# A change to a kernel

A Trainium2 kernel in raw Bass. Each change is traced through the code before it is run; then its result is given, and at the end why.

## The inputs

From the reference program:

~~~python
D_MODEL = 1024
BATCH = 1
SEQ = 512
DEPTH = 2
MEM_LEN = 256
EPS = 1e-6
SSM_HEADS = 16
SSM_HEAD_DIM = 64
D_SSM = SSM_HEADS * SSM_HEAD_DIM
SSM_GROUPS = 4
SSM_STATE = 128
SSM_CONV = 4
SSM_CHUNK = 128
CONV_CH = D_SSM + 2 * SSM_GROUPS * SSM_STATE
MLA_HEADS = 16
QK_NOPE = 64
QK_ROPE = 32
V_DIM = 64
Q_LORA = 384
KV_LORA = 256
D_ATTN = MLA_HEADS * V_DIM
ROPE_THETA = 10000.0
Q_BLOCK = 128
D_MIX = D_SSM + D_ATTN
_O1 = D_SSM
_O2 = _O1 + CONV_CH
_O3 = _O2 + SSM_HEADS
_O4 = _O3 + Q_LORA
_O5 = _O4 + KV_LORA
D_IN = _O5 + QK_ROPE
IN_SPLITS = (_O1, _O2, _O3, _O4, _O5)
MEM_HEADS = 4
MEM_HEAD_DIM = D_MODEL // MEM_HEADS
D_FF = 2816
FFN_CONV = 3
CTX_LEN = 256
GRID_W = 64
N_MIXERS = 3
HEAD_DIM = 64
N_HEADS = D_MODEL // HEAD_DIM
N_KV_HEADS = max(1, N_HEADS // 4)
NA_WIN_H = 8
NA_WIN_W = 16
NA_QCOLS = 16
NA_KCOLS = NA_QCOLS + NA_WIN_W
SWA_RADIUS = 128
D_FF_2 = ((8 * D_MODEL // 3 + 127) // 128) * 128
CONV_W = 3
RMS_EPS = 1e-6
NEG_INF = -1e30
def setup_inputs(seed=0):
    out = dict(first_inputs(seed))
    for name, value in second_inputs(seed + 1).items():
        if name != "x":
            out[name + "_2"] = value
    return out
def setup_inputs(seed=0):
    import zlib
    import numpy as np
    out = dict(_drawn_inputs(seed))
    spreads = {}
    factors = {'ssm_norm': 3.758,
     'q_norm': 4.401,
     'attn_out_norm': 3.351,
     'norm_mem_q': 8.0,
     'norm_mem_kv': 8.0,
     'norm_ffn': 3.464,
     'ffn_conv_b': 3.363,
     'g_attn_2': 8.0,
     'g_ffn_2': 6.501,
     'na_g_q_2': 8.0,
     'na_g_k_2': 8.0,
     'na_rpb_2': 6.698,
     'swa_g_q_2': 8.0,
     'swa_g_k_2': 8.0,
     'swa_sink_2': 8.0,
     'ffn_conv_b_2': 6.983}
    for name, (base, spread) in spreads.items():
        noise = np.random.default_rng([zlib.crc32(name.encode()), seed]).standard_normal(out[name].shape)
        drawn = base * np.exp(spread * noise) if base else spread * noise
        out[name] = jnp.asarray(drawn.astype(out[name].dtype))
    for name, factor in factors.items():
        out[name] = (out[name] * factor).astype(out[name].dtype)
    return out
~~~

## The kernel

This version passes the check below. Parts that the changes do not touch are left out, as marked.

~~~python
from contextlib import ExitStack
import numpy as np
import concourse.bass as bass
from concourse import mybir
F32 = mybir.dt.float32
F32R = mybir.dt.float32r
I32 = mybir.dt.int32
ALU = mybir.AluOpType
ACT = mybir.ActivationFunctionType
AX = mybir.AxisListType
P = 128
SEQ, CTX, DM = 512, 256, 1024
LAYERS = 2
KD = DM // P
QB = SEQ // P
EPS = 1e-6
SSM_HEADS, SSM_DIM, GROUPS, STATE = 16, 64, 4, 128
PER_GROUP = SSM_HEADS // GROUPS
XBC = (SSM_HEADS * SSM_DIM + 2 * GROUPS * STATE) // P
TAPS = 4
NOPE, ROPE, VD = 64, 32, 64
QL, KVL = 384 // P, 256 // P
MLA_HEADS, PAIRS = 16, 8
MEM = 256
MEM_HEADS = 4
FF = 2816 // P
FTAPS = 3
HEADS, HD, KV_HEADS = 16, 64, 4
# ... lines 29 to 69 left out
    at, tile, split, chunk = {}, 0, 0, 0
# ... lines 71 to 79 left out
    at, n = {}, 0
    def add(name, k):
        nonlocal n
        at[name] = n
# ... lines 84 to 100 left out
def build(nc, a_stream, a_x, a_mem, a_ctx, a_pos, a_cols, a_const, a_bias, a_mod, a_out):
    L, n_tiles = place_linears()
    COL, n_cols = columns()
    with ExitStack() as stack:
# ... lines 105 to 154 left out
        ps = stack.enter_context(nc.psum_tensor("ps", [P, 8, 512], F32))
        psf = ps[:, :, :].rearrange("p b n -> p (b n)")
        def cut(at, *shape, of=arena):
            n = int(np.prod(shape))
            assert at + n <= ARENA
            v = of[:, at:at + n]
            return v if len(shape) == 1 else v.rearrange(
                "p (" + " ".join("abc"[:len(shape)]) + ") -> p " + " ".join("abc"[:len(shape)]),
                **{k: s for k, s in zip("abc", shape)})
        def cut_parts(at, *shape):
            return cut(at, *shape, of=arena_parts)
        def K(name):
            return const[:, CONST_AT[name]:CONST_AT[name] + P]
        def col(key, i=0):
            return cols[:, bass.ds(COL[key] + i, 1)] if not isinstance(i, int) else cols[:, COL[key] + i:COL[key] + i + 1]
        ident, ones = K("ident"), K("ones")
        xbc = cut(0, XBC, SEQ)
        z = cut(8192, KD, SEQ)
        w_high, w_rest = cut_parts(18432, 2, TILE), cut_parts(20480, 2, TILE)
        small = cut(12288, SMALL, SEQ)
        qT = cut(15872, 4, SEQ)
        kT = cut(17920, 4, SEQ)
# ... lines 177 to 185 stand in the diff
            return spare[k // 4][0:16, k % 4, :]
        cbm = spare[0]
        btok = hc[:, 0:6, :].rearrange("p a b -> p (a b)").rearrange("p (g c n) -> p g c n", g=GROUPS, c=3)
        ecs, mdec = sq, conv
        cs_h = [prob[:, 0, 0:512], prob[:, 1, 0:512], probT[:, 0, 0:512], probT[:, 1, 0:512]]
        mod_tile = [spare[0][:, 0:2, :], spare[0][:, 2:4, :], sq[:, 0:2, :], sq[:, 2:4, :]]
        mod_acc = [ps[:, 5 + v, :] for v in range(2)]
        mod_whole = [spare[1][:, v, :] for v in range(2)]
        m_in = cut(14336, KD, MEM)
        m_h, m_rest = cut_parts(16384, KD, MEM), cut_parts(12288, KD, MEM)
        m_q = cut(4096, KD, SEQ)
        m_k = cut(8192, KD, MEM)
        m_v = cut(10240, 2, DM)
        glu = cut(0, FF, SEQ)
# ... lines 200 to 212 left out
        q2 = cut(0, KD, SEQ)
        k2 = cut(4096, KD, SEQ + CTX)
        v2 = cut(10240, 6, DM)
        v2_swa = cut(7168, 6, KV_HEADS * HD)
        qc2 = cut(16384, KD, CTX)
        v2_shifted = nc.alloc_sbuf_tensor_at("v2_shifted", [P, 3, DM], F32, offset=place["rstd"])
        na_prob = [quarters[:, 2 * s:2 * s + 2, :].rearrange("p a b -> p (a b)") for s in range(2)]
        na_probT = [cut(20480 + 1024 * s, 1024) for s in range(2)]
        swa_prob = [cut(8704 + 1024 * s, 1024) for s in range(2)]
        swa_probT = [cut(11264 + 1024 * s, 1024) for s in range(3)]
        bias_of = [t[:, :, :].rearrange("p a b -> p (a b)").rearrange("p (a b k) -> p a b k", a=2, b=QB) for t in (sq, conv)]
        S = {}
        for name in ("mem_in", "pos_in", "cols_in", "const_in", "tables_in", "ctx_in", "stored", "tile_used", "lin_free",
                     "sq_ready", "sq_added", "norm_mm", "mixed", "squared_gain", "final_done", "turned_sum", "spread", "var_ready", "std_ready", "newton", "rstd_ready", "normed", "modded",
                     "conv_base", "conv_tap", "xbc_ready", "silu_ready", "glu_ready",
# ... lines 228 to 235 stand in the diff
            S[name] = sem(name)
        landed = [sem(f"landed{i}") for i in range(RING)]
        bias_in = [sem(f"bias_in{i}") for i in range(2)]
        mod_landed = [sem(f"mod_landed{i}") for i in range(MOD_TILES)]
        x_in = [sem(f"x_in{k}") for k in range(KD)]
        def wait(eng, name, value):
            if not isinstance(value, int) or value > 0:
                eng.wait_ge(S[name] if isinstance(name, str) else name, value)
        def repeat(eng, count, body, tail=False, head=1):
            for i in range(head if count > 2 else 1):
# ... lines 246 to 254 left out
        class Norm:
            def __init__(self, n_chunks, width, features, exact=False, bank=4, pooled=False, tail=1, halves=True, turned=None, columns=1, slots=conv):
# ... lines 257 to 264 left out
                self.turned = turned
# ... lines 266 to 291 left out
        def pre_high_act(act, pre, ready, chunks):
            for k in chunks:
                for name, value in ready(k):
                    wait(act, name, value)
                act.activation(pre.high[k], x[:, k, :], ACT.Identity, scale=pre.gain_of(k)).then_inc(S["pre_high"], 1)
        def pre_rest_dve(dve, pre, chunks):
            for k in chunks:
                dve.wait_ge(S["pre_high"], pre.at + k + 1)
                dve.scalar_tensor_tensor(out=pre.rest[k], in0=x[:, k, :], scalar=pre.gain_of(k), in1=pre.high[k].bitcast(F32),
                                         op0=ALU.mult, op1=ALU.subtract).then_inc(S["pre_rest"], 1)
        def pre_scale_dve(dve, pre, lin, nm, to, name):
            dve.tensor_copy(rstd[:, :], nm.rows()).then_inc(S["pre_rows"], 1)
            dve.wait_ge(S["pre_rows"], pre.at // KD + 1)
# ... lines 305 to 307 left out
        def squares_act(act, nm, src, ready, chunks=None, before={}):
            for k in chunks or range(nm.n):
                if k in before:
                    before[k]()
                if k == 0:
                    wait(act, "norm_mm", nm.mm0)
                for name, value in ready(k):
                    wait(act, name, value)
                if k >= 4 and nm.adds:
                    act.wait_ge(S["sq_added"], nm.add0 + max(1, k - 4))
                elif k >= 4:
                    act.wait_ge(S["norm_mm"], nm.mm0 + k - 3)
                act.activation(sq[:, k % 4, :nm.w], src(k), ACT.Square).then_inc(S["sq_ready"], 1)
        def squares_pool(pool, nm, chunks=None):
# ... lines 322 to 329 left out
        def norm_pe(pe, nm, only=None):
            wait(pe, "std_ready", nm.i)
            wait(pe, "var_ready", nm.exact0)
            parts = [(std[:, :nm.w], "sq_added", nm.add0 + nm.adds)] if nm.adds else []
            parts += [(sq[:, k % 4, :nm.w], "sq_ready", nm.sq0 + k + 1) for k in range(nm.adds + bool(nm.adds), nm.n)]
            for n, (part, name, value) in enumerate(parts):
                if only and n not in only:
                    continue
                pe.wait_ge(S[name], value)
                if nm.turned is None:
                    mm = pe.matmul(ps[:, nm.bank, :nm.w], ones, part, start=n == 0, stop=n == len(parts) - 1)
                else:
                    c = nm.columns
                    weights = ones[:, 0:1] if c == 1 else pair_of_ones[:, n, :]
                    for t in range(nm.w // P):
                        at = (n * 4 + t) * c
                        mm = pe.matmul(ps[:, nm.bank, at:at + c], part[:, t * P:(t + 1) * P], weights, start=True, stop=True)
                mm.then_inc(S["norm_mm"], 1)
            assert len(parts) == nm.sums
# ... lines 349 to 360 left out
        def root_act(act, nm):
# ... lines 362 to 367 left out
            act.activation(root, total, ACT.Sqrt, bias=col("eps"), scale=1.0 / nm.features).then_inc(S["std_ready"], 1)
# ... lines 369 to 399 left out
        def scale_dve(dve, nm, src, gain_of, dst, chunks=None, ready=lambda k: ()):
            for k in chunks or range(nm.n):
                for name, value in ready(k):
                    wait(dve, name, value)
                dve.scalar_tensor_tensor(out=dst(k), in0=src(k), scalar=gain_of(k), in1=nm.rows(), op0=ALU.mult,
                                         op1=ALU.mult).then_inc(S["normed" if nm.counted else "final_done"], 1)
# ... lines 406 to 410 left out
        def split_dve(dve, nm, src, gain_of, high, rest, shift=None, moved=None, chunks=None, before=None, inverse=True):
# ... lines 412 to 414 left out
            def scale(k):
# ... lines 416 to 418 left out
            def leave(k):
                dve.wait_ge(S["half_ready"], nm.half0 + k + 1)
                to, top = rest(k), high(k).bitcast(F32)
                if moved:
                    ins = dve.tensor_tensor(to, moved(k), top, ALU.subtract)
                elif shift:
                    ins = dve.scalar_tensor_tensor(out=to, in0=slot(nm, k), scalar=shift(k), in1=top, op0=ALU.add,
                                                   op1=ALU.subtract)
                else:
                    ins = dve.tensor_tensor(to, slot(nm, k), top, ALU.subtract)
                ins.then_inc(S["rest_ready"], 1)
# ... lines 430 to 437 left out
        def high_act(act, nm, high, shift=None, moved=None, chunks=None):
            for k in chunks or range(nm.n):
                act.wait_ge(S["normed"], nm.normed0 + k + 1)
                to, of_ = high(k), slot(nm, k)
                if moved:
                    wait(act, "rest_ready", nm.half0 + k - 3)
                    act.activation(by_columns(moved(k), False), by_columns(of_, True), ACT.Identity, bias=shift(k))
                    act.activation(by_columns(to, False), by_columns(of_, True), ACT.Identity, bias=shift(k)).then_inc(S["half_ready"], 1)
                elif shift:
                    act.activation(to, of_, ACT.Identity, bias=shift(k)).then_inc(S["half_ready"], 1)
# ... lines 448 to 624 left out
        def linear_each(eng, lin, op, half=None, tail=False, head=1, ahead=0):
# ... lines 626 to 698 left out
        def heads_of(a):
            return slice(a * HD, (a + 1) * HD)
        def att_pe(pe, A, p, half, par, first, last, fill={}):
# ... lines 702 to 751 left out
        def att_dve(dve, A, p, half, par, first, last, then={}):
# ... lines 753 to 781 left out
        def att_act(act, A, p, half, par, first, last, then={}):
# ... lines 783 to 837 left out
        lat_high, lat_rest = lat_spaces[:QL + KVL], lat_spaces[QL + KVL:]
        mw_space = hc_parts[:, 0:6, :].rearrange("p a b -> p (a b)")
        SECTIONS = [(0, QL * P), (QL * P, 2 * QL * P), (2 * QL * P, (2 * QL + KVL) * P)]
        mw_high = [mw_space[:, 0:QL * P], mw_space[:, 2 * QL * P:3 * QL * P], rstd_parts[:, 0:KVL * P]]
        mw_rest = [mw_space[:, QL * P:2 * QL * P], mw_space[:, 3 * QL * P:4 * QL * P], rstd_parts[:, KVL * P:2 * KVL * P]]
# ... lines 843 to 913 left out
        def mla_pe(pe, l):
            units = mla_units(l)
            first = U_MLA[l]
            pe.wait_ge(S["normed"], N[l]["kv"].done)
# ... lines 918 to 922 left out
            pe.wait_ge(S["dt_d"], 15 * (l + 1))
# ... lines 924 to 1013 left out
        def mla_act(act, l):
            units = mla_units(l)
            lin = L["mla", l]
            def evac_k(p):
                par = p % 2
                if p >= FIRST_SPLIT:
                    act.wait_ge(S["k_proj"], l * (PAIRS - FIRST_SPLIT) + p - FIRST_SPLIT + 1)
# ... lines 1021 to 1031 left out
            def exps(un):
# ... lines 1033 to 1035 left out
                act.activation(un.prob, un.scores, ACT.Exp, bias=nmax[:, un.c], accum_out=psum_of[:, un.c]).then_inc(S["p_done"], 1)
            def copy(un):
# ... lines 1038 to 1040 left out
                act.activation(un.probT, un.turned, ACT.Copy).then_inc(S["pt_ready"], 1)
# ... lines 1042 to 1058 left out
        def mla_squares_pool(pool, nm, l):
# ... lines 1060 to 1069 left out
            for k in range(QL + KVL):
                pool.wait_ge(S["lat_high"], l * (QL + KVL) + k + 1)
                pool.tensor_tensor(lat_rest[k], small[:, k, :], lat_high[k].bitcast(F32), ALU.subtract).then_inc(S["lat_rest"], 1)
# ... lines 1073 to 1079 left out
        def rope_dve(dve):
# ... lines 1081 to 1085 left out
            def chain(ins):
                step[0] += 1
                ins.then_inc(S["ang"], 1)
# ... lines 1089 to 1118 left out
        def dt_act(act, l):
            a0, d0 = 9 * l, 15 * l
            def exponent():
# ... lines 1122 to 1126 left out
                act.activation(row_of(2), row_of(1), ACT.Exp, scale=-1.0).then_inc(S["dt_a"], 1)
                act.activation(decay_a[:, :], cols[r16, COL["a_log", l]:COL["a_log", l] + 1], ACT.Exp).then_inc(S["dt_a"], 1)
            def log():
                act.wait_ge(S["dt_d"], d0 + 1)
                act.activation(row_of(4), row_of(3), ACT.Ln).then_inc(S["dt_a"], 1)
            def ends():
                act.wait_ge(S["dt_d"], d0 + 14)
                for c in range(QB):
                    end = c * P + P - 1
                    act.activation(row_of(1)[:, c * P:(c + 1) * P], row_of(7)[:, c * P:(c + 1) * P], ACT.Exp, scale=-1.0,
                                   bias=row_of(7)[:, end:end + 1]).then_inc(S["dt_a"], 1)
            return exponent, log, ends
        def dt_dve(dve, l):
            a0, d0 = 9 * l, 15 * l
            def after(k, ins_of):
                wait(dve, "dt_d", d0 + k)
                ins_of().then_inc(S["dt_d"], 1)
# ... lines 1144 to 1150 left out
            after(4, lambda: dve.tensor_tensor(R(4), R(4), R(1), ALU.add))
            after(4, lambda: dve.reciprocal(R(6), R(5)))
            after(6, lambda: dve.tensor_tensor(R(4), R(4), R(2), ALU.mult))
            after(7, lambda: dve.tensor_tensor(R(4), R(4), R(6), ALU.mult))
            after(8, lambda: dve.scalar_tensor_tensor(out=R(0), in0=R(0), scalar=0.0, in1=R(4), op0=ALU.max, op1=ALU.add))
            after(9, lambda: dve.tensor_scalar(R(2), R(0), decay_a[:, 0:1], -1.0, ALU.mult, ALU.mult))
            for c in range(QB):
# ... lines 1158 to 1164 stand in the diff
                for c in range(QB):
                    at = (kind * QB + c) * 16
                    mm = pe.transpose(ps[:, 4, at:at + 16], row_of(row)[:, c * P:(c + 1) * P], ident[r16, 0:16])
            mm.then_inc(S["tcol"], 1)
        def tcol(kind, c, h0, hn):
            return tcols[:, kind, :].rearrange("p (c h) -> p c h", h=16)[:, c, h0:h0 + hn]
        CC = slice(0, QB)
        def ssd_pe(pe, l):
            pe.wait_ge(S["xbc_ready"], XBC * (l + 1))
            for j in range(KD):
                if j >= 2:
                    pe.wait_ge(S["xd_evac"], l * KD + j - 1)
                for c in range(QB):
                    mm = pe.transpose(ps[:, j % 2, c * P:(c + 1) * P], xbc[:, j, c * P:(c + 1) * P], ident)
                mm.then_inc(S["xs_t"], 1)
            pe.wait_ge(S["o_evac"], MLA_HEADS * (l + 1))
            for g in range(GROUPS):
                if g >= 2:
                    pe.wait_ge(S["b_evac"], l * GROUPS + g - 1)
                for c in range(QB - 1):
                    mm = pe.transpose(ps[:, 2 + g % 2, c * P:(c + 1) * P], xbc[:, KD + g, c * P:(c + 1) * P], ident)
                mm.then_inc(S["b_t"], 1)
            for g in range(GROUPS):
                if g >= 2:
                    pe.wait_ge(S["cb_evac"], l * GROUPS + g - 1)
                for c in range(QB):
# ... lines 1191 to 1235 stand in the diff
                act.activation(btok[:, g, :, :], ps[:, 2 + g % 2, 0:384].rearrange("p (c n) -> p c n", c=3), ACT.Copy)\
                   .then_inc(S["b_evac"], 1)
            root_act(act, N[l]["attn"])
            for g in range(GROUPS):
                at = l * SSM_HEADS + g * PER_GROUP
                if g > 0:
                    act.wait_ge(S["prev_step"], 5 * (l * GROUPS + g))
                for r in range(PER_GROUP):
# ... lines 1244 to 1258 stand in the diff
            attention_highs(act, l, GROUPS - 1)
        def attention_highs(act, l, g):
            for k in (2 * g, 2 * g + 1):
# ... lines 1262 to 1267 stand in the diff
            dve.wait_ge(S["dt_d"], 15 * (l + 1))
            for j in range(KD):
                dve.wait_ge(S["xs_t"], l * KD + j + 1)
                dve.tensor_tensor(xd[:, :, j * P:(j + 1) * P].rearrange("p c (h d) -> p c h d", h=2),
                                  ps[:, j % 2, :].rearrange("p (c h d) -> p c h d", c=QB, h=2),
                                  tcol(0, CC, 2 * j, 2).unsqueeze(3).to_broadcast([P, QB, 2, 64]), ALU.mult).then_inc(S["xd_evac"], 1)
            for g in range(GROUPS):
                dve.wait_ge(S["cb_done"], l * GROUPS + g + 1)
                dve.tensor_tensor(cbm[:, g, :].rearrange("p (c n) -> p c n", c=QB), ps[:, 4 + g % 2, :].rearrange("p (c n) -> p c n", c=QB),
                                  K("lower").unsqueeze(1).to_broadcast([P, QB, P]), ALU.mult).then_inc(S["cb_evac"], 1)
            for g in range(GROUPS):
# ... lines 1279 to 1316 stand in the diff
                for c in range(QB - 1):
                    ins = pool.tensor_tensor(xd2[:, c, :].rearrange("p (h d) -> p h d", h=4),
# ... lines 1319 to 1329 stand in the diff
                    act.wait_ge(S["xbc_ready"], l * XBC + i * 4 + (j - 3))
                act.activation(conv[:, j, :], ps[:, j, :], ACT.Identity, bias=col(("conv_b", l), m),
                               scale=col(("conv_w", l), m + (TAPS - 1) * XBC)).then_inc(S["conv_base"], 1)
                act.wait_ge(S["lin_free"], L["xbc", l].chunk0 + m + 1)
                act.activation(xbc[:, m, :], conv[:, j, :], ACT.Silu).then_inc(S["xbc_ready"], 1)
            linear_each(act, L["xbc", l], op, high)
        CB_FIRST = [l * (XBC + 2 * FF) for l in range(LAYERS)]
# ... lines 1337 to 1340 left out
        at = 0
        for l in range(LAYERS):
            TAPS_AT["xbc", l] = at
# ... lines 1344 to 1349 left out
        def taps_dve(dve, lin, base0, taps0, width, taps, then=None, half=None, head=1):
            inner = len(taps) - 1
            def op(i, j, m):
                dve.wait_ge(S["conv_base"], base0 + m + 1)
                for n, (w, shift) in enumerate(taps):
                    if n:
                        dve.wait_ge(S["conv_tap"], taps0 + m * inner + n)
                    if shift > 0:
                        to, of = conv[:, j, shift:width], ps[:, j, 0:width - shift]
                    else:
                        to, of = conv[:, j, 0:width + shift], ps[:, j, -shift:width]
# ... lines 1361 to 1366 left out
        def up_act(act, lin, key_w, key_b, base_tap, pair0, width, down, then=None, head=1, pre=None):
            def op(i, j, m):
                if pre and isinstance(i, int) and i == 0 and j < 2:
                    act.wait_ge(S["pre_scaled"], pre.scaled + j + 1)
                if not (isinstance(i, int) and i == 0):
                    act.wait_ge(S["glu_ready"], pair0 + i * 2 + (j // 2 - 1))
                act.activation(conv[:, j, :width], ps[:, j, :width], ACT.Identity, bias=col(key_b, m),
                               scale=col(key_w, m + base_tap * 2 * FF)).then_inc(S["conv_base"], 1)
# ... lines 1375 to 1403 left out
        D_AT, at = {}, 0
# ... lines 1405 to 1457 left out
        def down_dve(dve, key, to, width, gate=None, then={}, split=False):
            lin = L[key]
            def add(half):
                for m in range(4 * half, 4 * half + 4):
                    if gate is None:
                        ins = dve.tensor_tensor(to[:, m, :], to[:, m, :], ps[:, m, :width], ALU.add)
                    else:
                        ins = dve.scalar_tensor_tensor(out=to[:, m, :], in0=ps[:, m, :width], scalar=gate(m), in1=to[:, m, :],
                                                       op0=ALU.mult, op1=ALU.add)
                    ins.then_inc(S["lin_free"], 1)
# ... lines 1468 to 1490 left out
        def residual_dve(dve, lin, to, width, gate=None, then=None, half=None):
            def op(i, j, m):
                if gate is None:
                    ins = dve.tensor_tensor(to[:, m, :], to[:, m, :], ps[:, j, :width], ALU.add)
                else:
                    ins = dve.scalar_tensor_tensor(out=to[:, m, :], in0=ps[:, j, :width], scalar=gate(m), in1=to[:, m, :],
                                                   op0=ALU.mult, op1=ALU.add)
                ins.then_inc(S["lin_free"], 1)
# ... lines 1499 to 1505 left out
        def mod_load(act, l, g, j):
            at = group_at(l, g)
            wait(act, "mod_step", at * STEPS + 4 * (j + 1) - STEPS)
            src = a_mod[l, g, j] if isinstance(g, int) else a_mod[l, bass.ds(g, 1), j].rearrange("g p n -> (g p) n")
            act.dma_start(mod_tile[j].rearrange("p a b -> p (a b)"), src).then_inc(mod_landed[j], 16)
        def mod_tile_dve(dve, l, g, j):
            at = group_at(l, g)
            dve.wait_ge(mod_landed[j], at * 16 + 16)
            for kk in range(2):
                for v in range(2):
                    n, k = 4 * j + 2 * kk + v, 2 * j + kk
                    part, last = mod_tile[j][:, kk, :], n >= STEPS - 2
                    wait(dve, "mod_step", at * STEPS + (n - 1))
                    if last:
                        wait(dve, "mod_summed", at)
                    if n < 2:
                        dve.tensor_scalar(mod_acc[v], part, cond[:, k, v:v + 1], None, ALU.mult).then_inc(S["mod_step"], 1)
                    else:
                        dve.scalar_tensor_tensor(out=mod_whole[v] if last else mod_acc[v], in0=part, scalar=cond[:, k, v:v + 1],
                                                 in1=mod_acc[v], op0=ALU.mult, op1=ALU.add).then_inc(S["mod_step"], 1)
        def mod_sum_pe(pe, l, g):
            at = group_at(l, g)
            pe.wait_ge(S["mod_step"], at * STEPS + STEPS)
# ... lines 1529 to 1532 left out
            mm.then_inc(S["mod_summed"], 1)
        def mod_add_dve(dve, l, g):
            at = group_at(l, g)
            dve.wait_ge(S["mod_summed"], at + 1)
            if isinstance(g, int):
                to, bias = mod[:, l, 4 * g:4 * g + 4, :], cols[:, COL["b_mod", l] + 4 * g:COL["b_mod", l] + 4 * g + 4]
            else:
                to, bias = mod[:, l, bass.ds(g * 4, 4), :], cols[:, bass.ds(g * 4 + COL["b_mod", l], 4)]
# ... lines 1541 to 1632 left out
        def mem_pass(l):
            def units(p, half, par):
                out = []
                for hd in range(MEM_HEADS):
                    for b in range(QB):
                        qs = slice(b * P, (b + 1) * P)
                        out.append(dict(
# ... lines 1640 to 1642 left out
                            out=[(ps[:, 2 * (hd % 2) + c, qs],
                                  lambda kb, hd=hd, c=c: m_v[:, kb, hd * 256 + c * P:hd * 256 + (c + 1) * P]) for c in range(2)]))
# ... lines 1645 to 1661 left out
        N = []
        for l in range(LAYERS):
            N.append(dict(mix=Norm(KD, SEQ, DM, True, bank=5, tail=4 if l else 0, turned=4), q=Norm(QL, SEQ, QL * P, True, halves=False),
                          kv=Norm(KVL, SEQ, KVL * P, True, bank=5, halves=False),
                          attn=Norm(KD, SEQ, DM, True, bank=6, pooled=True, halves=False), ssm=Norm(KD, SEQ, DM, True, tail=0, turned=5),
# ... lines 1667 to 1680 left out
        QK_AT, at = {}, 0
# ... lines 1682 to 1697 left out
        def qk_act(act, key, width, scaled):
            q0 = QK_AT[key]
            scale, bias = (1.0, "hd_eps") if scaled else (1.0 / HD, "eps")
# ... lines 1701 to 1742 left out
            def cut(self, tiles, n):
                un = self.units[n]
                return tiles[n % len(tiles)][:, 0:un.step * len(un.heads)].rearrange("p (a k) -> p a k", a=len(un.heads))[:, :, 0:un.w]
# ... lines 1746 to 1850 left out
        NA = Duo(U_NA, INV_NA, na_blocks(), na_prob, na_probT, "na_evac", [("lin_free", L["v", 0].chunk0 + 1)],
# ... lines 1852 to 1899 left out
        def na_act(act):
# ... lines 1901 to 1904 left out
            N = len(NA.units)
# ... lines 1906 to 1956 left out
        SWA = Duo(U_SWA, INV_SWA, swa_blocks(), swa_prob, swa_probT, "swa_evac",
# ... lines 1958 to 1961 left out
        def swa_dve(dve):
# ... lines 1963 to 1990 left out
            N, per = len(SWA.units), len(SWA.units) // PAIRS
# ... lines 1992 to 2001 left out
        def swa_act(act):
            def high_of_pair(p):
                o_high_act(act, O_SWA + p, "swa_evac", (p + 1) * SWA_UNITS, o_high[:, p, :], h[:, p, :])
            N, per = len(SWA.units), len(SWA.units) // PAIRS
            for n in range(N + 1):
                if n < N:
                    un = SWA.units[n]
                    duo_exps_act(act, SWA, n)
                    for a in un.heads:
                        ins = act.activation(esink[:, un.block % 2, a:a + 1], cols[:, COL["sink"] + 2 * un.of.p + a:COL["sink"] + 2 * un.of.p + a + 1],
# ... lines 2012 to 2020 left out
        def of(t, w=None):
            return (lambda k: t[:, k, :]) if w is None else (lambda k: t[:, k, 0:w])
# ... lines 2023 to 2179 left out
        def _(dve):
            for l in range(LAYERS):
# ... lines 2182 to 2192 left out
                taps_dve(dve, L["xbc", l], CB_FIRST[l], TAPS_AT["xbc", l], SEQ, conv_taps(l))
# ... lines 2194 to 2208 left out
                if l == 0:
                    dve.wait_ge(S["cond_ready"], 1)
# ... lines 2211 to 2229 left out
            dve.tensor_scalar(nsink[:, :], cols[:, COL["sink"]:COL["sink"] + HEADS], -1.0, None, ALU.mult).then_inc(S["nsink_ready"], 1)
            for l in range(LAYERS):
                n = N2[l]
                if l == 0:
                    def end(k):
# ... lines 2235 to 2271 left out
        def _(act):
# ... lines 2273 to 2276 left out
            act.dma_start(posi[:, :], a_pos.to_broadcast([P, SEQ])).then_inc(S["pos_in"], 16)
            def down_squares(nm, src, lin, at=12):
                return {at + k: lambda k=k: squares_act(act, nm, src, freed(lin), [k]) for k in range(4)}
            for l in range(LAYERS):
                n = N[l]
                if l == 0:
                    act.wait_ge(S["const_in"], 16)
                    act.activation(root_t[:, 0:1], ones[:, 0:1], ACT.Sqrt)
                    squares_act(act, n["mix"], X, lambda k: [(x_in[k], 16)])
                    first_high(act, L["small", l])
                    act.wait_ge(S["cols_in"], 16)
                else:
                    squares_act(act, n["mix"], X, freed(L["down", l - 1]), range(4, KD))
# ... lines 2290 to 2297 left out
                else:
                    copy_act(act, L["small", l], lambda m: small[:, m, :], SEQ, skip=2)
                xbc_act(act, l)
                def latent_q():
                    squares_act(act, n["q"], of(small), lambda k: ())
                def latent_kv():
                    root_act(act, n["q"])
                    squares_act(act, n["kv"], lambda k: small[:, QL + k, :], lambda k: ())
                exponent, log, ends = dt_act(act, l)
                copy_act(act, L["z", l], lambda m: z[:, m, :], SEQ, ACT.Silu,
# ... lines 2308 to 2314 stand in the diff
                    return lambda: squares_act(act, n["mkv"], of(m_in), lambda k: [("mem_in", 16 * (l + 1))], chunks)
                def residuals(*chunks):
                    return lambda: squares_act(act, n["mq"], X, freed(L["out", l]), chunks)
                def both(*work):
                    return lambda: [w() for w in work]
                def scan(*chunks):
                    return lambda: high_act(act, n["ssm"], of(z_high), chunks=chunks)
                highs(act, L["out", l], {
                    1: both(lambda: root_act(act, n["ssm"]), scan(0, 1, 2)), 2: scan(3, 4, 5), 3: scan(6, 7), 4: memory(*range(KD)),
# ... lines 2324 to 2335 left out
                def outputs(k):
                    squares_act(act, n["ffn"], X, freed(L["mo", l]), [k])
                    pre_high_act(act, PRE["up", l], freed(L["mo", l]), [k])
                highs(act, L["mo", l], {k: lambda k=k: outputs(k) for k in range(KD)})
# ... lines 2340 to 2500 left out
    half, rot = ROPE // 2, np.r_[ROPE // 2:ROPE, 0:ROPE // 2]
# ... lines 2502 to 2508 left out
        for at in (64, 96):
# ... lines 2510 to 2512 left out
        put(("xbc", l), tiles_of(w[:, o[0]:o[1]]))
# ... lines 2514 to 2556 left out
    at, n = columns()
# ... lines 2558 to 2601 left out
    half = HD // 2
# ... lines 2603 to 2613 left out
def pack_bias(rpb):
    t = np.arange(SEQ)
    row, col = by_columns(t)
# ... lines 2617 to 2650 left out
~~~

## The check

Each version is built for the chip and then run in the instruction-level simulator with its race detector on. The run must end, and the outputs must be finite and agree with the reference within bounds. A version can fail by a data race, a semaphore race, a deadlock, NaN or inf, wrong values, a read of memory that it has not written, or a refusal by the build. The simulator fills memory that was never written with NaN and refuses most reads of bytes that still belong to an earlier tile.

## Change 1, to the kernel above

~~~diff
--- before.py
+++ after.py
@@ -177,9 +177,9 @@
         vT = cut(19968, 2 * QB, V1)
         dt_raw = small[:, QL + KVL, :]
         xd = cut(12288, QB, 1024)
-        prevs = cut(16384, 3, 256)
+        prevs_of = [cut(20480, 3, 256), cut(16384, 3, 256)]
+        skip = cut(21248, 2, P)
         xd2 = cut(17152, 3, 256)
-        ytmp = cut(17920, SEQ)
         tcols = cut(22528, 3, 4 * 16)
         spare = [t[:, :, :].rearrange("p a b -> p (a b)").rearrange("p (g n) -> p g n", n=SEQ) for t in (ctx, hc)]
         def row_of(k):
@@ -228,8 +228,8 @@
                      "h_half", "h_ready", "raw_half", "raw_used", "tile_half", "half_ready", "rest_ready", "gh_ready", "g_ready", "ang", "trig", "rope_done", "kpe_mul", "kpe_ready", "q_proj", "q_evac", "k_evac", "v_evac", "o_evac",
                      "mla_inv", "mla_pn", "sc_done", "biased", "max_raw", "nm_ready", "p_done", "ri_ready", "pn_done", "pt_done",
                      "pt_ready", "pv_done", "dt_a", "dt_d", "tcol", "xs_t", "xd_evac", "xd2_ready", "b_t", "b_evac", "cb_done",
-                     "cb_evac", "csb_done", "ecs_ready", "t_ready", "e_ready", "m_ready", "st_done", "prev_step",
-                     "cs_ready", "y_done", "y_evac", "yz_ready", "cond_ready", "mod_step", "mod_summed",
+                     "cb_evac", "csb_done", "ecs_ready", "skip_ready", "e_ready", "m_ready", "st_done", "prev_step",
+                     "cs_ready", "y_done", "y_evac", "cond_ready", "mod_step", "mod_summed",
                      "mod_ready", "gain_ready", "qsq_ready", "qsq_mm", "qstd_ready", "qrstd_ready", "rot_mm",
                      "rot_cos", "rot_sin", "roped", "shifted", "inv_spread", "inv_row", "sink_exp", "sum_ready", "mo_evac", "na_evac", "swa_evac", "o_high", "o_rest", "mo_high",
                      "k_proj", "lat_high", "lat_rest", "mw_high", "mw_rest", "pre_high", "pre_rest", "pre_rows", "pre_scaled", "nsink_ready"):
@@ -1158,7 +1158,10 @@
                 cc = slice(c * P, (c + 1) * P)
                 after(10, lambda: dve.tensor_tensor_scan(row_of(7)[:, cc], ones[r16, :], row_of(2)[:, cc], 0.0, ALU.mult, ALU.add))
             dve.wait_ge(S["tcol"], l + 1)
-            dve.tensor_copy(tcols[:, :, :], ps[:, 4, 0:192].rearrange("p (k n) -> p k n", k=3)).then_inc(S["dt_d"], 1)
+            turned = ps[:, 4, 0:192].rearrange("p (k n) -> p k n", k=3)
+            dve.tensor_copy(tcols[:, 0, :], turned[:, 0, :])
+            dve.tensor_copy(tcols[:, 2, :], turned[:, 2, :])
+            dve.tensor_scalar(tcols[:, 1, :], turned[:, 1, :], -1.0, None, ALU.mult).then_inc(S["dt_d"], 1)
         def dt_pe(pe, l):
             pe.wait_ge(S["dt_a"], 9 * (l + 1))
             for kind, row in enumerate((0, 7, 1)):
@@ -1191,45 +1194,55 @@
                     cc = slice(c * P, (c + 1) * P)
                     mm = pe.matmul(ps[:, 4 + g % 2, cc], xbc[:, KD + g, cc], xbc[:, KD + GROUPS + g, cc], start=True, stop=True)
                 mm.then_inc(S["cb_done"], 1)
-            def decays(g):
-                if g == 0:
-                    pe.wait_ge(S["xd_evac"], KD * (l + 1))
-                    pe.wait_ge(S["b_evac"], GROUPS * (l + 1))
-                for r in range(PER_GROUP):
+            def decays(g, heads):
+                for r in heads:
                     if g > 0:
                         at = l * SSM_HEADS + (g - 1) * PER_GROUP + r + 1
                         pe.wait_ge(S["ecs_ready"], at)
-                        pe.wait_ge(S["t_ready"], at)
+                        pe.wait_ge(S["e_ready"], at)
                     hd = g * PER_GROUP + r
                     pe.matmul(ps[:, r, :], ident[r16, hd:hd + 1].to_broadcast([16, P]), row_of(7), start=True,
                               stop=True).then_inc(S["csb_done"], 1)
-            norm_pe(pe, N[l]["attn"])
-            decays(0)
-            for g in range(GROUPS):
-                pe.wait_ge(S["cb_evac"], GROUPS * (l + 1))
+            def states(g):
                 pe.wait_ge(S["xd2_ready"], l * GROUPS + g + 1)
                 if g > 0:
                     pe.wait_ge(S["prev_step"], 5 * (l * GROUPS + g))
                 for c in range(QB - 1):
                     mm = pe.matmul(ps[:, 4 + c // 2, c % 2 * 256:c % 2 * 256 + 256], btok[:, g, c, :], xd2[:, c, :], start=True, stop=True)
                 mm.then_inc(S["st_done"], 1)
+            def outputs(g, q):
+                prevs, j = prevs_of[g % 2], 2 * g + q
+                heads = [(half, 2 * q + half, g * PER_GROUP + 2 * q + half) for half in range(2)]
+                if g > 0:
+                    pe.wait_ge(S["y_evac"], l * KD + j - 1)
+                pe.wait_ge(S["skip_ready"], l * KD + j + 1)
+                for half in range(2):
+                    pe.matmul(ps[heads_of(half), 6 + q, :], skip[:, q, half * 64:half * 64 + 64], xbc[:, j, :], start=True, stop=False)
+                pe.wait_ge(S["prev_step"], 5 * (l * GROUPS + g + 1))
+                pe.wait_ge(S["m_ready"], l * SSM_HEADS + heads[1][2] + 1)
+                pe.wait_ge(S["cs_ready"], l * SSM_HEADS + heads[1][2] + 1)
+                for c in range(QB):
+                    cc = slice(c * P, (c + 1) * P)
+                    for half, r, hd in heads:
+                        mm = pe.matmul(ps[heads_of(half), 6 + q, cc], xd[:, c, hd * 64:hd * 64 + 64], mdec[:, r, cc], start=False, stop=False)
+                    for half, r, hd in heads if c else ():
+                        mm = pe.matmul(ps[heads_of(half), 6 + q, cc], prevs[:, c - 1, r * 64:r * 64 + 64], cs_h[r][:, cc],
+                                       start=False, stop=c == QB - 1)
+                mm.then_inc(S["y_done"], 1)
+            norm_pe(pe, N[l]["attn"])
+            pe.wait_ge(S["xd_evac"], KD * (l + 1))
+            pe.wait_ge(S["b_evac"], GROUPS * (l + 1))
+            decays(0, range(PER_GROUP))
+            pe.wait_ge(S["cb_evac"], GROUPS * (l + 1))
+            states(0)
+            for g in range(GROUPS):
                 if g + 1 < GROUPS:
-                    decays(g + 1)
-                pe.wait_ge(S["prev_step"], 5 * (l * GROUPS + g + 1))
-                for q in range(2):
-                    heads = [(half, 2 * q + half, g * PER_GROUP + 2 * q + half) for half in range(2)]
-                    pe.wait_ge(S["m_ready"], l * SSM_HEADS + heads[1][2] + 1)
-                    pe.wait_ge(S["cs_ready"], l * SSM_HEADS + heads[1][2] + 1)
-                    if g > 0:
-                        pe.wait_ge(S["y_evac"], l * KD + 2 * (g - 1) + q + 1)
-                    for c in range(QB):
-                        cc = slice(c * P, (c + 1) * P)
-                        for half, r, hd in heads:
-                            mm = pe.matmul(ps[heads_of(half), 6 + q, cc], xd[:, c, hd * 64:hd * 64 + 64], mdec[:, r, cc], start=True, stop=c == 0)
-                        for half, r, hd in heads if c else ():
-                            mm = pe.matmul(ps[heads_of(half), 6 + q, cc], prevs[:, c - 1, r * 64:r * 64 + 64], cs_h[r][:, cc],
-                                           start=False, stop=True)
-                    mm.then_inc(S["y_done"], 1)
+                    decays(g + 1, (0, 1))
+                outputs(g, 0)
+                if g + 1 < GROUPS:
+                    decays(g + 1, (2, 3))
+                    states(g + 1)
+                outputs(g, 1)
         def ssd_act(act, l):
             for g in range(GROUPS):
                 act.wait_ge(S["b_t"], l * GROUPS + g + 1)
@@ -1244,15 +1257,14 @@
                     act.wait_ge(S["csb_done"], at + r + 1)
                     if g > 0:
                         act.wait_ge(S["cs_ready"], at - PER_GROUP + r + 1)
+                    act.activation(ecs[:, r, :], ps[:, r, :], ACT.Exp).then_inc(S["ecs_ready"], 1)
+                for r in range(PER_GROUP):
+                    if g > 0:
                         act.wait_ge(S["y_done"], l * KD + 2 * (g - 1) + r // 2 + 1)
-                    act.activation(ecs[:, r, :], ps[:, r, :], ACT.Exp).then_inc(S["ecs_ready"], 1)
                     for c in range(QB):
                         cc = slice(c * P, (c + 1) * P)
-                        ins = act.activation(mdec[:, r, cc], ps[:, r, cc], ACT.Relu, bias=tcol(1, c, g * PER_GROUP + r, 1), scale=-1.0)
-                    ins.then_inc(S["t_ready"], 1)
-                for r in range(PER_GROUP):
-                    act.wait_ge(S["t_ready"], at + r + 1)
-                    act.activation(mdec[:, r, :], mdec[:, r, :], ACT.Exp, scale=-1.0).then_inc(S["e_ready"], 1)
+                        ins = act.activation(mdec[:, r, cc], ps[:, r, cc], ACT.Exp, bias=tcol(1, c, g * PER_GROUP + r, 1))
+                    ins.then_inc(S["e_ready"], 1)
                 if g > 0:
                     attention_highs(act, l, g - 1)
             first_high(act, L["out", l])
@@ -1262,6 +1274,19 @@
                 act.wait_ge(S["y_evac"], l * KD + k + 1)
                 o_high_act(act, O_OUT[l] + k, "normed", N[l]["attn"].normed0 + k + 1, o_high[:, k, :], h[:, k, :])
         def ssd_dve(dve, l):
+            def previous(g):
+                at, p0, prevs = l * SSM_HEADS + g * PER_GROUP, 5 * (l * GROUPS + g), prevs_of[g % 2]
+                dve.wait_ge(S["st_done"], l * GROUPS + g + 1)
+                dve.wait_ge(S["ecs_ready"], at + PER_GROUP)
+                dve.tensor_copy(prevs[:, 0, :], ps[:, 4, 0:256]).then_inc(S["prev_step"], 1)
+                for c in (1, 2):
+                    dve.wait_ge(S["prev_step"], p0 + 2 * c - 1)
+                    end = c * P + P - 1
+                    dve.tensor_tensor(prevs[:, c, :].rearrange("p (r d) -> p r d", r=4), prevs[:, c - 1, :].rearrange("p (r d) -> p r d", r=4),
+                                      ecs[:, :, end:end + 1].to_broadcast([P, 4, 64]), ALU.mult).then_inc(S["prev_step"], 1)
+                    dve.wait_ge(S["prev_step"], p0 + 2 * c)
+                    dve.tensor_tensor(prevs[:, c, :], prevs[:, c, :], ps[:, 4 + c // 2, c % 2 * 256:c % 2 * 256 + 256], ALU.add)\
+                       .then_inc(S["prev_step"], 1)
             def rests_of(*chunks):
                 for k in chunks:
                     o_rest_dve(dve, O_OUT[l] + k, o_high[:, k, :], h_parts[:, k, :], h[:, k, :])
@@ -1279,38 +1304,30 @@
                 at = l * SSM_HEADS + g * PER_GROUP
                 if g == 0:
                     inverse_dve(dve, N[l]["attn"])
-                p0 = 5 * (l * GROUPS + g)
-                dve.wait_ge(S["st_done"], l * GROUPS + g + 1)
-                dve.wait_ge(S["ecs_ready"], at + PER_GROUP)
-                dve.tensor_copy(prevs[:, 0, :], ps[:, 4, 0:256]).then_inc(S["prev_step"], 1)
-                for c in (1, 2):
-                    dve.wait_ge(S["prev_step"], p0 + 2 * c - 1)
-                    end = c * P + P - 1
-                    dve.tensor_tensor(prevs[:, c, :].rearrange("p (r d) -> p r d", r=4), prevs[:, c - 1, :].rearrange("p (r d) -> p r d", r=4),
-                                      ecs[:, :, end:end + 1].to_broadcast([P, 4, 64]), ALU.mult).then_inc(S["prev_step"], 1)
-                    dve.wait_ge(S["prev_step"], p0 + 2 * c)
-                    dve.tensor_tensor(prevs[:, c, :], prevs[:, c, :], ps[:, 4 + c // 2, c % 2 * 256:c % 2 * 256 + 256], ALU.add)\
-                       .then_inc(S["prev_step"], 1)
-                for r in range(PER_GROUP):
-                    dve.wait_ge(S["e_ready"], at + r + 1)
-                    dve.tensor_tensor(mdec[:, r, :], mdec[:, r, :], cbm[:, g, :], ALU.mult).then_inc(S["m_ready"], 1)
-                scale_dve(dve, N[l]["attn"], of(h), lambda k: col(("attn_norm", l), k), of(h), chunks=(2 * g, 2 * g + 1))
+                if g == 0:
+                    previous(0)
+                for q in range(2):
+                    for r in (2 * q, 2 * q + 1):
+                        dve.wait_ge(S["e_ready"], at + r + 1)
+                        dve.scalar_tensor_tensor(out=mdec[:, r, :], in0=mdec[:, r, :], scalar=1.0, in1=cbm[:, g, :],
+                                                 op0=ALU.min, op1=ALU.mult).then_inc(S["m_ready"], 1)
+                    j = 2 * g + q
+                    if j >= 2:
+                        dve.wait_ge(S["y_done"], l * KD + j - 1)
+                    dve.tensor_scalar(skip[:, q, :], ident, col(("dskip", l), j), None, ALU.mult).then_inc(S["skip_ready"], 1)
+                    scale_dve(dve, N[l]["attn"], of(h), lambda k: col(("attn_norm", l), k), of(h), chunks=(j,))
                 if g > 0:
                     rests_of(2 * g - 2, 2 * g - 1)
                 for q in range(2):
                     j = 2 * g + q
-                    dve.wait_ge(S["y_done"], l * KD + j + 1)
-                    if j:
-                        dve.wait_ge(S["yz_ready"], l * KD + j)
-                    dve.scalar_tensor_tensor(out=ytmp, in0=xbc[:, j, :], scalar=col(("dskip", l), j), in1=ps[:, 6 + q, :],
-                                             op0=ALU.mult, op1=ALU.add).then_inc(S["y_evac"], 1)
-                    dve.wait_ge(S["y_evac"], l * KD + j + 1)
+                    if q and g + 1 < GROUPS:
+                        previous(g + 1)
                     if j == KD - 1:
                         rests_of(KD - 2, KD - 1)
-                    dve.tensor_tensor(z[:, j, :], z[:, j, :], ytmp, ALU.mult).then_inc(S["yz_ready"], 1)
+                    dve.wait_ge(S["y_done"], l * KD + j + 1)
+                    dve.tensor_tensor(z[:, j, :], z[:, j, :], ps[:, 6 + q, :], ALU.mult).then_inc(S["y_evac"], 1)
         def ssd_pool(pool, l):
-            for g in range(GROUPS):
-                at = l * SSM_HEADS + g * PER_GROUP
+            def weighted(g):
                 pool.wait_ge(S["xd_evac"], l * KD + 2 * g + 2)
                 if g > 0:
                     pool.wait_ge(S["st_done"], l * GROUPS + g)
@@ -1319,11 +1336,16 @@
                                              xd[:, c, g * 256:(g + 1) * 256].rearrange("p (h d) -> p h d", h=4),
                                              tcol(2, c, 4 * g, 4).unsqueeze(2).to_broadcast([P, 4, 64]), ALU.mult)
                 ins.then_inc(S["xd2_ready"], 1)
-                if g > 0:
-                    pool.wait_ge(S["y_done"], l * KD + 2 * g)
+            weighted(0)
+            for g in range(GROUPS):
+                at = l * SSM_HEADS + g * PER_GROUP
                 for r in range(PER_GROUP):
+                    if g > 0:
+                        pool.wait_ge(S["y_done"], l * KD + 2 * (g - 1) + r // 2 + 1)
                     pool.wait_ge(S["ecs_ready"], at + r + 1)
                     pool.tensor_tensor(cs_h[r], xbc[:, KD + GROUPS + g, :], ecs[:, r, :], ALU.mult).then_inc(S["cs_ready"], 1)
+                    if r == 1 and g + 1 < GROUPS:
+                        weighted(g + 1)
         def xbc_act(act, l):
             def op(i, j, m):
                 if not (isinstance(i, int) and i == 0):
@@ -2308,7 +2330,7 @@
                          then={0: latent_q, 1: latent_kv, 2: lambda: root_act(act, n["kv"]), 3: exponent, 4: log, 6: ends})
                 mla_act(act, l)
                 ssd_act(act, l)
-                squares_act(act, n["ssm"], of(z), lambda k: [("yz_ready", l * KD + k + 1), ("cs_ready", (l + 1) * SSM_HEADS),
+                squares_act(act, n["ssm"], of(z), lambda k: [("y_evac", l * KD + k + 1), ("cs_ready", (l + 1) * SSM_HEADS),
                                                              ("prev_step", 5 * (l + 1) * GROUPS)])
                 act.dma_start(m_in[:, :, :], a_mem).then_inc(S["mem_in"], 16)
                 def memory(*chunks):
~~~

### Trace

1. Hunks in order.
 - Hunk 1: `prevs` becomes two buffers, arena 20480..21248 (even g) and 16384..17152 (odd g). `skip` is new at 21248..21504. `ytmp` is gone.
 - Hunk 2: semaphores `t_ready` and `yz_ready` are removed, and `skip_ready` is added.
 - Hunk 3: `tcols` is written by three DVE instructions, with plane 1 negated and one `dt_d` increment.
 - Hunk 4: the PE order changes. `decays` is split by heads (banks 0-3), `states` uses banks 4-5, and `outputs` uses banks 6-7 with a skip matmul first.
 - Hunk 5: ACT writes `mdec` as one Exp from PSUM, followed by `e_ready`.
 - Hunk 6: `previous(g)` becomes a DVE function.
 - Hunk 7: in the DVE group loop, `mdec` gets min and mult, `skip` is written, and `z` is multiplied directly from PSUM with `y_evac`. `rests_of(KD - 2, KD - 1)` changes place.
 - Hunk 8: pool's `weighted` runs ahead, and the `y_done` wait becomes per head.
 - Hunk 9: the squares of z wait on `y_evac`.

2. `tcols`. Do two writes without an increment leave readers unordered? Readers wait for `dt_d` at 15*(l+1), raised by the third DVE instruction. The Trainium skill's TensorE page says the VectorE queue is strict FIFO, and one increment keeps the total at 15. Plane 1 now holds -cs. Exp(ps + bias) gives exp(cs_i - cs_j), capped by `op0=ALU.min` with 1.0. The old form was exp(-relu(cs_j - cs_i)), which is the same value unless the raw exponential overflows. Then inf capped at 1 is 1 again, before the mask in `cbm`. The final values agree, whatever a NaN/inf check on intermediates might say.

3. The skip matmul. `skip[:, q, ...]` is diag(dskip), so skip.T @ xbc[:, j] is dskip * xbc, with shape [64, 512] per half. `start=True` covers the full 512 columns of bank 6+q on two quadrants. As the Trainium skill's PSUM page has it, that clears and sets bits for the bank in those quadrants only, so the other half is untouched. The later `start=False` matmuls therefore add. The c=0 columns never carry stop, but that page says `last_mm` has no effect. The arithmetic closes.

4. Bank 6 also serves `norm_pe(pe, N[l]["attn"])`. Can `outputs(0, 0)` overwrite the sums too early? It waits for `skip_ready` at 1, which DVE raises after `inverse_dve` and `previous(0)`. `inverse_dve` depends on the ACT root, so the overwrite comes after the root. Its body is left out.

5. PE, ACT, DVE and pool, first trip with l=0.
 - PE: `decays(0)` gives csb_done 4. `states(0)` needs xd2_ready 1, from `weighted(0)`, and gives st_done 1.
 - ACT: ecs_ready reaches 4 and e_ready 4.
 - DVE: `previous(0)` raises prev_step to 5, then m_ready 2, skip_ready 1, m_ready 4, skip_ready 2.
 - Pool: cs_ready 2, then `weighted(1)` needs st_done 1 and gives xd2_ready 2.
 - PE: `decays(1, (0, 1))` needs ecs_ready and e_ready 1 and 2. `outputs(0, 0)` gives y_done 1. `decays(1, (2, 3))` gives csb_done 8, `states(1)` gives st_done 2, and `outputs(0, 1)` gives y_done 2.
 - DVE: j=0 gives y_evac 1. For j=1, `previous(1)` needs st_done 2 and ecs_ready 8. ACT can supply 8 from csb_done 8 and cs_ready 4. Then y_evac 2.

 No cycle forms in this trip.

6. Middle trip, g=1. ACT's `attention_highs(act, l, 0)` waits for y_evac 1 and 2, already raised in DVE's g=0 trip. DVE's `rests_of(0, 1)` comes after those increments. `outputs(1, 0)` waits for y_evac 1 (j=2) and `outputs(1, 1)` for 2 (j=3), so each bank is drained before reuse. `skip[:, 0]` for j=2 is rewritten after y_done 1, its last reader's count. `previous(2)` rewrites 20480..21248 after DVE has passed y_done 2, so the g=0 readers have finished. Slot reuse is ordered.

7. Last trip, g=3, DVE tail. The old order at j=7 was: wait y_done 8, instruction with `.then_inc(S["y_evac"], 1)`, `dve.wait_ge(S["y_evac"], l * KD + j + 1)`, then `rests_of(KD - 2, KD - 1)`. The new order is `if j == KD - 1: rests_of(KD - 2, KD - 1)`, then `dve.wait_ge(S["y_done"], l * KD + j + 1)`, then the `z` product that raises `y_evac`. Is the input of `rests_of(7)` available so early?
 - It calls `o_rest_dve(dve, O_OUT[l] + k, o_high[:, k, :], h_parts[:, k, :], h[:, k, :])`, which takes `o_high[:, 7, :]`.
 - That chunk is written by ACT in `attention_highs(act, l, GROUPS - 1)`, for k in (6, 7).
 - Before each write ACT runs `act.wait_ge(S["y_evac"], l * KD + k + 1)`: 7 for k=6, and 8 for k=7.
 - At this point in layer 0 DVE has raised y_evac for j=0..6, so it stands at 7. The only printed increment of `y_evac` is DVE's own z product, and the eighth is queued behind `rests_of`.

8. Following that. Chunk 6 gets through: y_evac 7 lets ACT write it, and DVE can form its rest. For chunk 7, ACT waits for y_evac 8. DVE waits for ACT's high of chunk 7, and the instruction raising y_evac to 8 is later in DVE's own order. PE can finish y_done 8, but that releases neither. The body of `o_rest_dve` is left out. The subtraction of a high part made on ACT needs a cross-engine wait, indexed by `O_OUT[l] + k`. If it had no such wait, the result would be an unordered read of `o_high` instead. Both readings fail, and the cyclic one fits the index argument and the `o_high` semaphore.

9. Remaining places. `skip` and even `prevs` lie where `w_rest` starts (20480). `first_high` of "out" follows `attention_highs(act, l, 2)`, which waits for y_evac 6, so even `prevs` is free by then. `skip` is live until y_done 8. Which engine writes the first `w_rest` tile is left out, so this stays open. It comes no earlier than the finding. `weighted(g + 1)` waits for st_done g+1 before rewriting `xd2`, and pool's `cs_h` waits for y_done per head pair, matching `r // 2`. The squares of z wait for y_evac, now raised by the write of z itself.

10. Weighing. The wait cycle at j=7 of layer 0 is certain on every schedule: DVE's rest of chunk 7 needs ACT's high, which needs y_evac 8, which DVE has not yet issued. The possible overlap with `w_rest` ranks below it. The forecast is a hang near the end of the first layer's scan.

Verdict before the run: it deadlocks (chance of passing: 4 in 100).

### Result

The version produced NaN or inf.

~~~text
NonfiniteError: dt.float32@ps_set+1024:[[4096, 128], [1, 128]]_acted has 93 nonfinite elements, 0.567626953125%
~~~

## Trying a fix

The message names an activation on `ps`: 4096 is one partition's 8 * 512 elements, so offset 1024 in elements is bank 2, first chunk. 93 of 128 * 128 results are nonfinite. That fits the new Exp reading `ps[:, r, cc]` with bias -cs_j. Since cs falls along a chunk, cs_i - cs_j is positive for i before j; above about 88 it overflows. Step 2 saw this inf, but `ALU.min` comes after the refused write. A repair must bound the exponent before Exp. Relu(cs_j - cs_i), then Exp with scale -1, does so on ACT; it needs positive plane 1 and a `t_ready` wait. The cycle of steps 7 and 8, likely hidden behind this stop, is mended too: chunk 7's rest follows the eighth `y_evac`.

~~~diff
--- before.py
+++ after.py
@@ -229,5 +229,5 @@
                      "mla_inv", "mla_pn", "sc_done", "biased", "max_raw", "nm_ready", "p_done", "ri_ready", "pn_done", "pt_done",
                      "pt_ready", "pv_done", "dt_a", "dt_d", "tcol", "xs_t", "xd_evac", "xd2_ready", "b_t", "b_evac", "cb_done",
-                     "cb_evac", "csb_done", "ecs_ready", "skip_ready", "e_ready", "m_ready", "st_done", "prev_step",
+                     "cb_evac", "csb_done", "ecs_ready", "skip_ready", "t_ready", "e_ready", "m_ready", "st_done", "prev_step",
                      "cs_ready", "y_done", "y_evac", "cond_ready", "mod_step", "mod_summed",
                      "mod_ready", "gain_ready", "qsq_ready", "qsq_mm", "qstd_ready", "qrstd_ready", "rot_mm",
@@ -1159,8 +1159,5 @@
                 after(10, lambda: dve.tensor_tensor_scan(row_of(7)[:, cc], ones[r16, :], row_of(2)[:, cc], 0.0, ALU.mult, ALU.add))
             dve.wait_ge(S["tcol"], l + 1)
-            turned = ps[:, 4, 0:192].rearrange("p (k n) -> p k n", k=3)
-            dve.tensor_copy(tcols[:, 0, :], turned[:, 0, :])
-            dve.tensor_copy(tcols[:, 2, :], turned[:, 2, :])
-            dve.tensor_scalar(tcols[:, 1, :], turned[:, 1, :], -1.0, None, ALU.mult).then_inc(S["dt_d"], 1)
+            dve.tensor_copy(tcols[:, :, :], ps[:, 4, 0:192].rearrange("p (k n) -> p k n", k=3)).then_inc(S["dt_d"], 1)
         def dt_pe(pe, l):
             pe.wait_ge(S["dt_a"], 9 * (l + 1))
@@ -1264,6 +1261,8 @@
                     for c in range(QB):
                         cc = slice(c * P, (c + 1) * P)
-                        ins = act.activation(mdec[:, r, cc], ps[:, r, cc], ACT.Exp, bias=tcol(1, c, g * PER_GROUP + r, 1))
-                    ins.then_inc(S["e_ready"], 1)
+                        ins = act.activation(mdec[:, r, cc], ps[:, r, cc], ACT.Relu, bias=tcol(1, c, g * PER_GROUP + r, 1), scale=-1.0)
+                    ins.then_inc(S["t_ready"], 1)
+                    act.wait_ge(S["t_ready"], at + r + 1)
+                    act.activation(mdec[:, r, :], mdec[:, r, :], ACT.Exp, scale=-1.0).then_inc(S["e_ready"], 1)
                 if g > 0:
                     attention_highs(act, l, g - 1)
@@ -1323,8 +1322,8 @@
                     if q and g + 1 < GROUPS:
                         previous(g + 1)
+                    dve.wait_ge(S["y_done"], l * KD + j + 1)
+                    dve.tensor_tensor(z[:, j, :], z[:, j, :], ps[:, 6 + q, :], ALU.mult).then_inc(S["y_evac"], 1)
                     if j == KD - 1:
                         rests_of(KD - 2, KD - 1)
-                    dve.wait_ge(S["y_done"], l * KD + j + 1)
-                    dve.tensor_tensor(z[:, j, :], z[:, j, :], ps[:, 6 + q, :], ALU.mult).then_inc(S["y_evac"], 1)
         def ssd_pool(pool, l):
             def weighted(g):
~~~

Relu gives an exponent of at most zero, so Exp stays within 0 and 1. `t_ready` rises 16 per layer and is waited on by its own engine after the increment, so it closes no cycle; `e_ready` keeps its counts and still frees the bank. One semaphore returns where two had gone. The eighth `y_evac` now precedes the last rests. The open risk is an overlap of `skip` with the first `w_rest` write, whose lines are left out. Chance of passing: 72 in 100.

The patched version failed with a data race.

~~~text
RaceCondition: Single-core race (core 0)
WRITE(arena_parts_54) without proper synchronization with prior op READ(arena) which is PE instruction #1579, but this WRITE is only synchronized with PE instructions through #1578.
Prior Instruction I-2045 :  PE Matmult wait:S[skip_ready]>=7 out=[dt.float32@ps_set+3072:[[4096, 64], [1, 512]]] in=[dt.float32@arena_set+3072:[[23040, 128], [1, 512]], dt.float32@arena_set+21248:[[23040, 128], [1, 64]]] start_tensor_calc=True stop_tensor_calc=False tile_size=(128, 64) tile_position=(0, 0) 
Current Instruction I-31256 :  PL TensorTensor wait:S[raw_used]>=48 out=[dt.float32r@arena_parts_54_set+20992:[[23040, 128], [1, 512]]] in=[dt.float32@ring_set+512:[[4096, 128], [1, 512]], dt.float32@arena_parts_54_set+18944:[[23040, 128], [1, 512]]] op=AluOpType.subtract  update:S[raw_used]++1
~~~

### A second try, on top of the first

The first fault is gone: the nonfinite activation no longer shows, nor does a deadlock, and the run meets the overlap that step 9 left open. The PE matmul waiting for `skip_ready` 7 reads arena 21248, `skip[:, 0]` for j=6. Pool's subtract writes 20992 to 21504, the second half of the first `w_rest` tile, likely "out"'s. `ssd_pool` ends on `y_done` l * KD + 6, raised by the last matmul of `outputs(2, 1)`, #1578; #1579 opens `outputs(3, 0)`. The line `skip = cut(21248, 2, P)` put a buffer live until `y_done` 8 under that tile. Pool must therefore wait for KD * (l + 1) before leaving the scan. That covers `skip[:, 1]` too. Moving `skip` would depend on left-out users of the new place.

~~~diff
--- before.py
+++ after.py
@@ -1346,4 +1346,5 @@
                     if r == 1 and g + 1 < GROUPS:
                         weighted(g + 1)
+            pool.wait_ge(S["y_done"], KD * (l + 1))
         def xbc_act(act, l):
             def op(i, j, m):
~~~

The wait places every skip matmul before Pool's next write, and `y_done` reaches KD * (l + 1) from PE, ACT and DVE work that needs nothing further of Pool: `cs_ready` is complete by then. So no cycle arises, and no count or space changes. The remaining risk is another fault that the race report hid, such as a left-out writer elsewhere in the reused ranges or a wrong value in the second layer. Chance of passing: 80 in 100.

The patched version passed the check.

The run confirms the two tries' patches together; none was on a chip. The patch cures both faults. The move of `rests_of` rests on a guess at `o_rest_dve`, left out, and was not run alone. Given up are the single Exp pass and Pool's overlap with the last two `outputs`; the first half of the tile, clear of `skip`, waits too. `ALU.min` now caps nothing. Placing `skip` at 17920, where `ytmp` stood, is another candidate.

## Why change 1 failed

Two rules decide. The check's own text fails a version for NaN or inf, and the message names the result of an activation, so it is judged before any later mask or cap. The removed `ACT.Relu` had kept the exponent at or below 0.

The second concerns reused bytes: a writer on another engine must be ordered after the last reader. `ytmp` at 17920 ended below both weight buffers, `w_high` at 18432 and `w_rest` at 20480. `skip` lies inside the range of `w_rest`, and Pool's last wait in the scan covered none of the last four skip matmuls, two each for j=6 and j=7.

On a chip, an inf capped at 1.0 before `cbm` multiplies it would be finite, so if Exp gives +Inf past its range, only the checker objects to the overflow. The unordered write over `skip` is a real hazard there.

The trace in hindsight. Step 2 reached the overflow and dropped it: "Then inf capped at 1 is 1 again", with the remark "whatever a NaN/inf check on intermediates might say". The stated check lists NaN or inf as a failure, so the overflow could not be dropped. Neither the sign of cs nor its spread over 128 steps was worked out, though the scan is printed; the decay values are not.

Step 9 saw that `skip` lies in `w_rest` and is live until `y_done` 8, but left the matter open for want of the writer. It turned out to be Pool, whose last `y_done` wait in `ssd_pool` is printed and reaches only 6. Its sentence "It comes no earlier than the finding" is false: the write races with the skip matmul of j=6, which must finish before `y_evac` 7, and the write itself follows ACT's `first_high` of "out", which needs no `y_evac` past 6, so neither of the two waits for anything of the cycle.

The cycle of steps 7 and 8 was ranked as certain and first. The overflow precedes it, since each group's Exp runs before DVE reaches j=7 of that layer. The cycle remains likely: no run reported it, and the body of `o_rest_dve` is left out. The patched version does not have it, because `rests_of(KD - 2, KD - 1)` now follows the increment of `y_evac`.

To carry over. When a change moves a clamp from before an exponential to after it, bound the exponent over all elements, masked ones included; a cap in the next instruction comes too late for a check that rejects inf on the way. When it moves a buffer into a reused range, compare its last reader with the last wait of every engine that may write there next.
